# A change to a kernel

A Trainium2 kernel in raw Bass. Each change is traced through the code before it is run; then its result is given, and at the end why.

## The inputs

From the reference program:

~~~python
D_MODEL = 2048
BATCH = 1
SEQ = 256
DEPTH = 1
H_A = 8
DQK_A = 128
DV_A = 256
D_A = H_A * DV_A
QK_A = H_A * DQK_A
CHUNK = 64
CONV_K = 4
H_B = 16
D_NOPE = 128
D_ROPE = 64
D_HQK = D_NOPE + D_ROPE
D_VB = 128
D_B = H_B * D_VB
Q_LORA = 512
KV_LORA = 512
Q_BLOCK = 128
ROPE_THETA = 10000.0
EPS = 1e-6
NEG_INF = -1e30
SPLIT_SIZES = (QK_A, QK_A, D_A, D_A, H_A, H_A, D_A, Q_LORA, KV_LORA, D_ROPE, D_B, D_MODEL, D_MODEL)
N_IN = sum(SPLIT_SIZES)
MIX_WIDTH = D_MODEL
FOURIER_WIDTH = MIX_WIDTH // 2
N_FOURIER_GROUPS = 4
FOURIER_GROUP_DIM = FOURIER_WIDTH // N_FOURIER_GROUPS
ATTN_WIDTH = MIX_WIDTH - FOURIER_WIDTH
HEAD_DIM = 128
N_HEADS = ATTN_WIDTH // HEAD_DIM
WINDOW_DILATIONS = ((128, 1), (512, 4), (2048, 16))
D_FF = 4 * D_MODEL
IN_WIDTH = FOURIER_WIDTH + 3 * ATTN_WIDTH
RMS_EPS = 1e-6
_drawn_inputs = setup_inputs
def setup_inputs(seed=0):
    out = dict(first_inputs(seed))
    for name, value in second_inputs(seed + 1).items():
        if name != "x":
            out[name + "_2"] = value
    return out
def setup_inputs(seed=0):
    import zlib
    import numpy as np
    out = dict(_drawn_inputs(seed))
    spreads = {}
    factors = {'norm_g': 6.729,
     'mlstm_norm_g': 31.607,
     'q_lat_g': 8.0,
     'kv_lat_g': 8.0,
     'q_norm_g': 8.0,
     'k_norm_g': 8.0,
     'norm_mix_g_2': 19.491,
     'norm_mlp_g_2': 19.856,
     'norm_final_g_2': 7.493}
    for name, (base, spread) in spreads.items():
        noise = np.random.default_rng([zlib.crc32(name.encode()), seed]).standard_normal(out[name].shape)
        drawn = base * np.exp(spread * noise) if base else spread * noise
        out[name] = __import__('jax').numpy.asarray(drawn.astype(out[name].dtype))
    for name, factor in factors.items():
        out[name] = (out[name] * factor).astype(out[name].dtype)
    return out
~~~

## The kernel

This version passes the check below. Parts that the changes do not touch are left out, as marked.

~~~python
import concourse.bass as bass
from concourse import mybir
from contextlib import ExitStack, contextmanager
import numpy as np
P = 128
TOK, TT = 256, 2
D = 2048
KT = D // P
CW = 512
H_A, DK_A, DV_A = 8, 128, 256
H_B, D_NOPE, D_ROPE, D_HQK = 16, 128, 64, 192
H_2, HD_2 = 8, 128
LORA = 512
FG, FD = 4, 256
N_COS = FD // 2 + 1
N_SLABS = 4
EPS = 1e-6
BIG = 1e30
PIECE = 2 * CW
RING = 4
NORM_FULL = 8
NORM_LORA = 2
NORM_UP = 4
UP_W = 256
UP_CHUNKS = D // UP_W
UNITS = 1 + 4 * (4 + 4 + 8 + 4 + 2 + 8) + 14 + 4 * (4 + 4 + 4) + 4 * 8 + 4 * 4 + 4 * N_SLABS * 8
STEPS = 8
SUM_AT = (1, 2, 4, 5)
PAIRS = 2 * N_SLABS - 1
END_ORDER = (2, 3, 0, 1)
UNITS_MLP = UNITS - N_SLABS * 32
UNITS_IN = 1 + 4 * 6
PAIRS_IN = 7
GROUPS_IN = (1, 4)
SUM_AT_IN = [(2, 5)] + [(3, 5)] * 4 + [(2, 5)] * 2
ORDER_IN = [(0, 2, 1, 3, 5, 4, 6, 7) if at[0] == 2 else (0, 2, 3, 1, 5, 4, 6, 7) for at in SUM_AT_IN]
def _sum_units():
    units = [UNITS_IN + STEPS * p + i for p in range(PAIRS_IN) for i in SUM_AT_IN[p]]
    first = [UNITS_MLP + 32 * (q // 2) + 16 + STEPS * (q % 2) for q in range(PAIRS)]
    return units + [f + i for f in first for i in SUM_AT]
SUM_UNITS = _sum_units()
SUMS_IN = 2 * PAIRS_IN
def _pieces():
    where, first = [], []
    for u in range(UNITS):
        first.append(len(where))
        if u in SUM_UNITS:
            where += [(u, 0, PIECE, False), (u, PIECE, CW, False), (u, 0, PIECE, True), (u, PIECE, PIECE, True)]
        else:
            where += [(u, 0, PIECE, False), (u, PIECE, PIECE, False)]
    return where, first
WHERE, FIRST_PIECE = _pieces()
PIECES = len(WHERE)
DEEP = FIRST_PIECE[UNITS_MLP]
RING_DEEP = RING + 2
def place_of(piece):
    if piece < DEEP:
        return piece % RING
    if piece >= PIECES - RING:
        return piece % RING + RING_DEEP
    n = (piece - DEEP) % RING_DEEP
    return RING + n if n < 2 else (DEEP + n - 2) % RING
CONSTS = {}
PARAMS = {}
def _columns(table, names):
    at = 0
    for name, n in names:
        table[name] = slice(at, at + n)
        at += n
    return at
N_CONSTS = _columns(CONSTS, [("ident", 128), ("attn_mask", 384), ("ml_mask", 256)])
EARLY = {}
N_EARLY = _columns(EARLY, [("tri", 128), ("ones", 128), ("inv_freq", 32)])
N_PARAMS = _columns(PARAMS, [("norm_g", 16), ("ml_g", 16), ("q_lat_g", 4), ("kv_lat_g", 4), ("q_nope_g", 1),
                             ("k_nope_g", 1), ("mix_g", 16), ("mlp_g", 16), ("conv_w", 64), ("gate_b", 16),
                             ("q_rope_g", 64), ("k_rope_g", 64)])
LATENT = ("r0", "v0", "r1", "v1", "k0", "v2", "k1", "v3", "k2", "q0", "k3", "q1", "q2", "q3")
def _latent_groups():
    put = {(c, j): [] for c in range(15) for j in range(8)}
    for c, name in enumerate(LATENT):
# ... lines 81 to 87 stand in the diff
LATENT_GROUPS = _latent_groups()
ASIDE = (2, 3, 4)
class Tally:
    def __init__(self):
        self.n, self.reg, self.step = 0, None, 0
    def add(self, k=1):
        self.n += k
    def at(self, ahead=0):
        v = self.n + ahead
        return v if self.reg is None else self.reg * self.step + v
    def cycle(self, period):
        v = self.n // period + 1
        return v if self.reg is None else self.reg * (self.step // period) + v
@contextmanager
def loop(eng, count, steps):
    with eng.Fori(0, count) as i:
        first = {t: t.n for t in steps}
        for t, k in steps.items():
            t.reg, t.step = i, k
        yield i
    for t, k in steps.items():
        assert t.n == first[t] + k, (t.n - first[t], k)
        t.n, t.reg = first[t] + count * k, None
def build(nc, stream, x_in, consts_in, early_in, params_in, pos_in, dft_in, alibi_in, fg_in, wf_in, z_store, ga_store, gb_store,
          out):
    f32, f32r, i32 = mybir.dt.float32, mybir.dt.float32r, mybir.dt.int32
    ALU, ACT, AX = mybir.AluOpType, mybir.ActivationFunctionType, mybir.AxisListType
    MUL, ADD, SUB, MAX, MIN = ALU.mult, ALU.add, ALU.subtract, ALU.max, ALU.min
    ctx = ExitStack()
    with ctx:
        base = 16512
        K = 1024
        def place(name, shape, dt, kb):
            return nc.alloc_sbuf_tensor_at(name, shape, dt, offset=base + int(kb * K))
        raw = place("raw", [P, RING, 2 * PIECE], f32, 0)
        w_hi = place("w_hi", [P, RING, PIECE], f32r, 32)
        w_lo = place("w_lo", [P, RING, PIECE], f32r, 48)
        a_both = place("a_both", [P, KT, 2, TOK], f32r, 64)
        a_hi, a_lo = a_both[:, :, 0, :], a_both[:, :, 1, :]
        nat = place("nat", [P, TT, D], f32, 96)
        qk_t = place("qk_t", [P, 2 * H_A, TOK], f32, 112)
        v_a = place("v_a", [P, TT, H_A, DV_A + 1], f32, 128)
        lat_hi = place("lat_hi", [P, 8, TOK], f32r, 144.25)
        lat_lo = place("lat_lo", [P, 8, TOK], f32r, 152.25)
        z1 = place("z1", [P, TT, D], f32, 160.25)
        z2 = place("z2", [P, TT, D], f32, 176.25)
        scr = place("scr", [P, D], f32, 160.25)
        small = place("small", [P, TOK], f32, 170.25)
        qn_t = place("qn_t", [P, H_B, TOK], f32, 112)
        kn_t = place("kn_t", [P, H_B, TOK], f32, 128)
        yb = place("yb", [P, TT, D], f32, 144.25)
        qr_t = place("qr_t", [P, H_B // 2, TOK], f32, 160.25)
        kr_t = place("kr_t", [P, H_B // 2, TOK], f32, 168.25)
        v_b = place("v_b", [P, TT, D], f32, 176.25)
        xs_hi = place("xs_hi", [P, 2, 4, P], f32r, 144.25)
        xs_lo = place("xs_lo", [P, 2, 4, P], f32r, 148.25)
        joined = place("joined", [P, 4, CW], f32, 152.25)
        w_sum_vo = place("w_sum_vo", [P, 2, 2 * PIECE], f32, 160.25)
        w_sum_z = place("w_sum_z", [P, 2, 2 * PIECE], f32, 176.25)
        x_whole = place("x_whole", [P, CW], f32, 188.25)
        xs = place("xs", [P, 4, P], f32, 190.25)
        ga = place("ga", [P, TT, D], f32, 112)
        gb = place("gb", [P, TT, D], f32, 128)
        x_of = {"r0": place("x_r0", [P, TT, CW], f32, 64), "r1": place("x_r1", [P, TT, CW], f32, 72),
                "k0": place("x_k0", [P, TT, CW], f32, 80), "k2": place("x_k2", [P, TT, CW], f32, 76),
                "q0": place("x_q0", [P, TT, CW], f32, 72), "q1": place("x_q1", [P, TT, CW], f32, 76),
                "q2": place("x_q2", [P, TT, CW], f32, 92), "q3": place("x_q3", [P, TT, CW], f32, 88)}
        roped_of = [place("roped0", [P, TT, CW], f32, 68), place("roped1", [P, TT, CW], f32, 76)]
        shared_of = [place(f"shared{m}", [P, TT, 4 * D_ROPE], f32, kb) for m, kb in enumerate((84, 86, 84, 86))]
        rope_b = place("rope_b", [P, TT, CW], f32, 84)
        sq_odd = place("sq_odd", [P, TT, CW], f32, 88)
        sq_last = place("sq_last", [P, TT, CW], f32, 92)
        cos_g = place("cos_g", [P, TT, D_ROPE], f32, 94)
        sin_g = place("sin_g", [P, TT, D_ROPE], f32, 94.5)
        dft = place("dft", [P, 2, 3 * FD], f32, 112)
        wf = place("wf", [P, FG, 2, FD], f32, 118)
        g_sb = place("g_sb", [P, 2, 2, FD], f32, 126)
        cos_part = place("cos_part", [P, 2, N_COS], f32, 130)
        re_sb = place("re_sb", [P, 2, FD], f32, 134)
        y2 = place("y2", [P, TT, H_2 * HD_2], f32, 136)
# ... lines 168 to 206 left out
        squares_of = {"r0": stg2, "r1": sq_odd, "k0": stg2, "k1": sq_odd, "k2": stg2, "q0": sq_odd, "k3": stg2,
                      "q1": sq_odd, "q2": stg2, "q3": sq_last}
# ... lines 209 to 282 left out
        proj_read = sem("proj_read")
        t_done = sem("t_done")
        t_hi = sem("t_hi")
        t_by_act = sem("t_by_act")
# ... lines 287 to 477 left out
        def _(pe):
# ... lines 479 to 483 left out
            def group(src, by, n=4):
                if len(readers) > 1:
                    pe.wait_ge(used[readers[-2]], readers[-2].at(-1 if readers[-1] is readers[-2] else 0))
                readers.append(by)
# ... lines 488 to 493 left out
            def group_aside(src):
# ... lines 495 to 497 left out
                asides.append(by_dve.n)
# ... lines 499 to 530 left out
            def turn(buf, ready):
                first = []
                def put(g):
                    if not first:
                        first.append(by_dve.n)
                    ready(g)
                    group(from_nat(buf, g), by_dve)
                def tail(j):
                    if 1 <= j <= 6:
                        put(j - 1)
                def head(j):
                    if 2 <= j <= 3:
                        put(j + 4)
# ... lines 544 to 717 left out
            def latent_slot(c, j):
                for kind, m, part in LATENT_GROUPS[c, j]:
                    if kind == "r":
                        if part == 0:
                            pe.wait_ge(roped, m + 1)
                        group(from_nat(roped_of[m], part), by_act)
                    elif kind == "q":
                        if part == 0:
                            pe.wait_ge(proj_read, 2 * chunk.n)
                        group(from_nat(x_of[f"q{m}"], part), by_act)
                    elif kind == "k":
                        if part == 0:
                            pe.wait_ge(k_scaled, m + 1)
                        group(from_nat(x_of[f"k{m}"], part) if part < 2 else from_nat(shared_of[m], 0), by_act)
                    else:
                        if part == 0:
                            a_first.append(by_dve.n)
                        (group_aside if part in ASIDE else lambda src: group(src, by_dve))(from_nat(nat, part))
# ... lines 736 to 853 left out
            def channels_dft(g):
# ... lines 855 to 858 left out
                for c2 in range(2):
                    for part, ks in enumerate((slice(0, N_COS), slice(N_COS, FD))):
                        for ct in range(2):
                            table = (1 + part) * FD + c2 * P
# ... lines 863 to 988 left out
        def _(act):
# ... lines 990 to 1195 left out
            def latent_slot(c, j):
                for kind, m, part in LATENT_GROUPS[c, j]:
                    f = 4 * m + 2 * part
                    if kind == "r":
                        out_group(qr_t[:, f:f + 2, :])
                    elif kind == "q":
                        out_group(qn_t[:, f:f + 2, :], par_c("q_nope_g"))
                    elif kind == "k" and part < 2:
                        out_group(kn_t[:, f:f + 2, :], par_c("k_nope_g"))
                    elif kind == "k":
                        out_group(kr_t[:, 2 * m:2 * m + 2, :])
                    else:
                        if part in (4, 6):
                            act.wait_ge(squared, 6 if part == 4 else 10)
                        high(a_hi, 2 * part, "ml_g", 2 * part, [bank_b] if part in ASIDE else tbank)
                        aside.add(part in ASIDE)
# ... lines 1212 to 1247 left out
            for c, name in enumerate(LATENT):
# ... lines 1249 to 1265 left out
                if name == "q3":
# ... lines 1267 to 1482 left out
        def _(dve):
# ... lines 1484 to 1710 left out
            def join_mixed(p, part):
                mixed, m = parts_in[1 - p % 2], joined
                if part == 0:
# ... lines 1714 to 1822 left out
            def latent_behind(c, j):
# ... lines 1824 to 1829 left out
                kind, m = name[0], int(name[1])
                if kind == "v":
                    return
                x, sq = x_of[name], squares_of[name]
                if j == 0:
                    dve.wait_ge(proj_read, chunk.at() * 2)
                    width = D_ROPE if kind == "r" else D_NOPE
                    n = CW // width
                    if kind == "q":
# ... lines 1839 to 1841 left out
                    dst = {"r": ss_qr, "q": ss_q, "k": ss_k}[kind][:, :, 0 if kind == "k" else n * m:][:, :, 0:n]
# ... lines 1843 to 1847 left out
                if j == 0 and kind == "q":
                    V.scalar_tensor_tensor(dst, dst, D_HQK * EPS, ss_qr[:, :, 4 * m:4 * m + 4], ADD, ADD).then_inc(pow_asked, 1)
                if j == 0 and kind == "k":
# ... lines 1851 to 1854 left out
                if j == 1 and kind == "r":
# ... lines 1856 to 1864 left out
                if j == 1 and kind == "k":
# ... lines 1866 to 1874 left out
            def latent_slot(c, j):
                latent_behind(c, j)
                for kind, m, part in LATENT_GROUPS[c, j]:
                    if kind == "a":
                        low(a_hi, a_lo, 2 * part, "ml_g", 2 * part, [bank_b] if part in ASIDE else tbank)
                        aside.add(part in ASIDE)
# ... lines 1881 to 2068 left out
            def add_mixed(q, part):
# ... lines 2070 to 2072 left out
                if part == 0:
# ... lines 2074 to 2184 left out
def _stream(i):
# ... lines 2186 to 2190 left out
    parts.append(small.reshape(KT, P, P).transpose(1, 0, 2).reshape(1, P, KT * P))
# ... lines 2192 to 2200 left out
    for kind, part in (("q", uq[:, :, :D_NOPE]), ("r", uq[:, :, D_NOPE:]), ("k", ukv[:, :, :D_NOPE]),
                       ("v", ukv[:, :, D_NOPE:])):
        latent[kind] = _units(part.reshape(LORA, -1))
# ... lines 2204 to 2207 left out
    for n in range(N_SLABS):
        parts.append(_units_up(i["w_up_2"][0][:, n * D:(n + 1) * D]))
        down = i["w_down_2"][0][n * D:(n + 1) * D, :]
        parts.append(_pair_units(down) if n < N_SLABS - 1 else
# ... lines 2212 to 2255 left out
def kernel(**inputs):
# ... lines 2257 to 2274 left out
    ap = {n: nc.dram_tensor(n, a.shape, mybir.dt.from_np(a.dtype), kind="ExternalInput").ap() for n, a in arrays.items()}
    stores = [nc.dram_tensor(n, (P, TT, D), f32, kind="Internal").ap() for n in ("z_store", "ga_store", "gb_store")]
    out = nc.dram_tensor("out", (TOK, D), f32, kind="ExternalOutput").ap()
# ... lines 2278 to 2280 left out
~~~

## The check

Each version is built for the chip and then run in the instruction-level simulator with its race detector on. The run must end, and the outputs must be finite and agree with the reference within bounds. A version can fail by a data race, a semaphore race, a deadlock, NaN or inf, wrong values, a read of memory that it has not written, or a refusal by the build. The simulator fills memory that was never written with NaN and refuses most reads of bytes that still belong to an earlier tile.

## Change 1, to the kernel above

~~~diff
--- before.py
+++ after.py
@@ -81,7 +81,8 @@
         kind, m = name[0], int(name[1])
         later = {"r": (4, 5), "k": (3, 4, 5), "q": (0, 1), "v": ()}[kind]
         for part, n in enumerate(later):
-            put[c + 1 + n // 2, n % 2].append((kind, m, part))
+            slots = ((14, 1), (14, 2)) if name == "q3" else None
+            put[slots[part] if slots else (c + 1 + n // 2, n % 2)].append((kind, m, part))
     for g, at in enumerate(((8, 0), (9, 0), (13, 0), (13, 1), (14, 0), (14, 1), (14, 3), (14, 4))):
         put[at].append(("a", 0, g))
     return put
~~~

### Trace

1. The diff has one hunk, in `_latent_groups`. `slots` is `((14, 1), (14, 2))` for "q3" and `None` otherwise. It moves the two q3 transpose groups. It touches the shared table, the transpose banks `tbank`, the semaphores behind `group`, the source `x_q3` and the destination `qn_t`. No shape or allocation changes.

2. Table by hand. q3 has c = 13 and `later` = (0, 1). Before, parts 0 and 1 went to (14,0) and (14,1). Now they go to (14,1) and (14,2). Both keys exist because `put` covers c 0..14 and j 0..7. For another name such as q2 (c = 12), `slots` is None, so the key stays (13,0) and (13,1). For "v" the inner loop is empty. Indexing `slots[part]` uses parts 0 and 1 only, so the build meets no bad key here.

3. Order in chunk 14. The "a" groups are appended after the names. Before: q3.0, a4 | q3.1, a5 | none | a6 | a7. After: a4 | q3.0, a5 | q3.1 | a6 | a7. PE, ACT and DVE all iterate `LATENT_GROUPS[c, j]`, so all three get the same new order. The DVE lines after its "a" branch are left out, so its accounting for ACT groups is not printed.

4. Can a bank be rewritten before its reader ends? a4 is in `ASIDE = (2, 3, 4)` and uses `bank_b`. In `LATENT_GROUPS` alone, the ordinary sequence becomes q3.0 (act), a5 (dve), q3.1 (act), a6 (dve), a7 (dve). `group` waits on `used[readers[-2]]` with -1 only if the last two readers are the same. Before q3.1, the pair is act, dve: the wait takes the newest act count, q3.0. Each wait names the group two places back, so alternation is handled. At q3.0 and a5 the earlier aside a4 may be included in a dve count, which only waits for more: a4 is already issued, so that is no cycle in itself.

5. Do the a groups overwrite `x_q3` before its later read? `a_both` starts at 64 and holds 2 KiB per K tile; group g covers two tiles, 64+4g to 68+4g. a4 is 80..84, a5 is 84..88, a6 is 88..92, a7 is 92..96. `x_q3` is `place("x_q3", ..., 88)`, 4 KiB, thus 88..92. Only a6 overlaps. a4 and a5, which now precede q3 reads, do not touch it. q3.1 at (14,2) is issued before a6 at (14,3); ACT writes a6's high half only after a6's transposes, and the Trainium skill says matmuls start and complete in program order, a transpose being a matmul in transpose mode. The one-slot margin holds.

6. Squares: `sq_last` at 92..96 is read or written by DVE for q3. ACT does `act.wait_ge(squared, 6 if part == 4 else 10)` before parts 4 and 6. Neither a4's wait nor a6's place changed. a4's 80..84 overlaps `x_k0`, whose transposes lie at chunks 6 and 7. It does not overlap anything of q3.

7. Can ACT hang at a4, now ahead of q3.0? It needs squared 6, while all ten non-v names are squared in order; the sixth is q0, long before. DVE squares q3 after `dve.wait_ge(proj_read, chunk.at() * 2)`, which does not name q3's transposes. The tenth square therefore does not depend on the moved groups by any printed line.

8. PE's q3 wait is `pe.wait_ge(proj_read, 2 * chunk.n)` at part 0, moved one slot later. If `chunk` is constant inside a chunk the target is the same and only met more easily. Where PE adds to `chunk` is left out, so an advance between slots 0 and 1 cannot be excluded.

9. Is slot (14,2) visited by all engines? Previously it was empty at chunk 14. The callers that run chunk 14, and the ACT lines at `if name == "q3"`, are left out. The visited j of 0, 1, 3 and 4 is known from use; j = 2 lies between them, and a plain loop would reach it. A missed call would leave `qn_t` tiles 14 and 15 unwritten. Nothing printed shows a miss.

10. Destination: `qn_t[:, f:f + 2, :]` with f = 12 and 14 occupies 124..128 KiB, outside `a_both` and `nat`. The number of ACT groups is unchanged, so later totals agree.

11. Weighing: the riskiest access is the read of `x_q3` at (14,2) against the a6 write at 88..92, closed by PE order with a6 at (14,3). Bank reuse closes in `readers[-2]`. The remaining risk is the unseen drivers of chunk 14. The forecast is a pass.

Verdict before the run: it passes the check (chance of passing: 77 in 100).

### Result

The version passed the check. It also gave the right result on a Trainium2 chip.

## Why change 1 passed

A near version failed with a data race:

~~~text
RaceCondition: Single-core race (core 0)
WRITE(sq_last_93) without proper synchronization with prior op READ(x_q2_83) which is PE instruction #3476, but this WRITE is only synchronized with PE instructions through #3475.
Prior Instruction I-4996 :  PE Matmult wait:S[t_by_act]>=20 out=[dt.float32@tbank1_set:[[512, 128], [1, 128]]] in=[dt.float32@cst_130_set:[[768, 128], [1, 128]], dt.float32@x_q2_83_set+256:[[1024, 128], [1, 128]]] start_tensor_calc=True stop_tensor_calc=True is_transpose=True tile_size=(128, 128) tile_position=(0, 0) 
[cut]
~~~

From that version to this one:

~~~diff
--- before.py
+++ after.py
@@ -82,5 +82,5 @@
         later = {"r": (4, 5), "k": (3, 4, 5), "q": (0, 1), "v": ()}[kind]
         for part, n in enumerate(later):
-            slots = {"q2": ((13, 1), (14, 0)), "q3": ((14, 1), (14, 2))}.get(name)
+            slots = ((14, 1), (14, 2)) if name == "q3" else None
             put[slots[part] if slots else (c + 1 + n // 2, n % 2)].append((kind, m, part))
     for g, at in enumerate(((8, 0), (9, 0), (13, 0), (13, 1), (14, 0), (14, 1), (14, 3), (14, 4))):
~~~

The nearest failure is a late transpose reading bytes that the next squares overwrite. `x_q2` and `sq_last` both start at 92 KiB, and `squares_of` gives q3 `sq_last`. DVE starts q3's squares in chunk 14, slot 0, after `dve.wait_ge(proj_read, chunk.at() * 2)`. That wait likely covers PE work up to q3's projection, which includes slot (13,1) but not slot (14,0).

The near version put q2's part 1 in (14,0). Its message names that pair: a write of `sq_last` against PE #3476 reading `x_q2`, while the write is ordered only through #3475. The `+256` fits part 1. Here `slots` is None for q2, so `c + 1 + n // 2, n % 2` gives (13,0) and (13,1), inside the covered work, as in the original kernel.

The moved q3 groups read `x_q3`, at 88 to 92 KiB. The next printed writer of those bytes is group a6, in slot (14,3). q3's last transpose is in (14,2), and the PSUM and TensorE pages say matmuls start and complete in program order, so a6's transposes finish after it and the readers that write `a_both` follow them. The deciding rule, that a wait must cover the last reader before its bytes are rewritten, comes from the code and the message.

The trace in hindsight. The forecast was right. Step 5 decided it: of the a groups `x_q3` meets only a6, and q3's part 1 is issued one slot before. Step 4 has a false statement: "At q3.0 and a5 the earlier aside a4 may be included in a dve count". If asides stay out of `readers`, as its own sequence assumes, the last two readers there are both act, so both waits are act counts. Step 6 named `sq_last` without pairing it with `x_q2`, the near version's fault. Steps 3, 8 and 9 met left-out lines; the pass settles the chunk advance and the visit to (14,2).

To carry over. When transpose groups move to later slots, list every buffer sharing the source's bytes and check that the next writer's wait covers the new last read, including scratch used by the following chunk's squares.
